# A change to a kernel

A Trainium2 kernel in raw Bass. Each change is traced through the code before it is run; then its result is given, and at the end why.

## The inputs

From the reference program:

~~~python
D_MODEL = 1024
BATCH = 1
SEQ = 512
DEPTH = 1
CHUNK = 64
MEM_LEN = 256
MIX_DIM = D_MODEL
GLA_HEADS = 4
GLA_DV = MIX_DIM // 2 // GLA_HEADS
GLA_DK = GLA_DV // 2
GLA_GATE_RANK = 16
GLA_TAU = 16.0
SB_HEADS = 8
SB_HD = MIX_DIM // 2 // SB_HEADS
SB_BLOCK = 128
MEM_HEADS = 4
MEM_HD = D_MODEL // MEM_HEADS
N_EXPERTS = 32
TOP_K = 4
D_EXPERT = D_MODEL
SWIGLU_LIMIT = 7.0
SWIGLU_ALPHA = 1.702
EXPERT_BLOCK = 128
EPS = 1e-5
Q_G = GLA_HEADS * GLA_DK
V_G = GLA_HEADS * GLA_DV
SB_W = SB_HEADS * SB_HD
IN_SPLITS = (Q_G, Q_G, V_G, GLA_GATE_RANK, V_G, SB_W, SB_W, SB_W)
IN_DIM = sum(IN_SPLITS)
IN_OFFSETS = tuple(int(v) for v in np.cumsum(IN_SPLITS)[:-1])
kernel_name = "hybrid_gla_stickbreak_moe_block"
_drawn_inputs = setup_inputs
def setup_inputs(seed: int = 0) -> dict:
    key = jax.random.key(seed)
    ks = jax.random.split(key, 24)
    def nrm(k, shape, scale):
        return jax.random.normal(k, shape, jnp.float32) * scale
    def gain(k, shape):
        return 1.0 + 0.05 * jax.random.normal(k, shape, jnp.float32)
    L = DEPTH
    return {
        'x': nrm(ks[0], (BATCH, SEQ, D_MODEL), 1.0),
        'mem': nrm(ks[1], (BATCH, MEM_LEN, D_MODEL), 1.0),
        'g_mix': gain(ks[2], (L, D_MODEL)),
        'w_in': nrm(ks[3], (L, D_MODEL, IN_DIM), D_MODEL ** -0.5),
        'w_gla_gate': nrm(ks[4], (L, GLA_GATE_RANK, Q_G), GLA_GATE_RANK ** -0.5),
        'b_gla_gate': nrm(ks[5], (L, Q_G), 0.5),
        'g_gla_head': gain(ks[6], (L, GLA_DV)),
        'w_out': nrm(ks[7], (L, MIX_DIM, D_MODEL), MIX_DIM ** -0.5),
        'g_mem_q': gain(ks[8], (L, D_MODEL)),
        'g_mem_kv': gain(ks[9], (L, D_MODEL)),
        'w_mq': nrm(ks[10], (L, D_MODEL, MEM_HEADS * MEM_HD), D_MODEL ** -0.5),
        'w_mk': nrm(ks[11], (L, D_MODEL, MEM_HEADS * MEM_HD), D_MODEL ** -0.5),
        'w_mv': nrm(ks[12], (L, D_MODEL, MEM_HEADS * MEM_HD), D_MODEL ** -0.5),
        'w_mo': nrm(ks[13], (L, MEM_HEADS * MEM_HD, D_MODEL), (MEM_HEADS * MEM_HD) ** -0.5),
        'g_ffn': gain(ks[14], (L, D_MODEL)),
        'w_router': nrm(ks[15], (L, D_MODEL, N_EXPERTS), D_MODEL ** -0.5),
        'b_router': nrm(ks[16], (L, N_EXPERTS), 0.01),
        'w_gu': nrm(ks[17], (L, N_EXPERTS, D_MODEL, 2 * D_EXPERT), D_MODEL ** -0.5),
        'b_gu': nrm(ks[18], (L, N_EXPERTS, 2 * D_EXPERT), 0.02),
        'w_down': nrm(ks[19], (L, N_EXPERTS, D_EXPERT, D_MODEL), D_EXPERT ** -0.5),
        'b_down': nrm(ks[20], (L, N_EXPERTS, D_MODEL), 0.02),
        'g_final': gain(ks[21], (D_MODEL,)),
    }
def setup_inputs(seed=0):
    import zlib
    import numpy as np
    out = dict(_drawn_inputs(seed))
    spreads = {}
    factors = {'b_gu': 5.846, 'b_down': 6.682}
    for name, (base, spread) in spreads.items():
        noise = np.random.default_rng([zlib.crc32(name.encode()), seed]).standard_normal(out[name].shape)
        drawn = base * np.exp(spread * noise) if base else spread * noise
        out[name] = __import__('jax').numpy.asarray(drawn.astype(out[name].dtype))
    for name, factor in factors.items():
        out[name] = (out[name] * factor).astype(out[name].dtype)
    return out
~~~

## The kernel

This version passes the check below. Parts that the changes do not touch are left out, as marked.

~~~python
from contextlib import ExitStack
import numpy as np
import concourse.bass as bass
from concourse import mybir
F32 = mybir.dt.float32
F32R = mybir.dt.float32r
I32 = mybir.dt.int32
U32 = mybir.dt.uint32
ALU = mybir.AluOpType
ACT = mybir.ActivationFunctionType
AX = mybir.AxisListType
P = 128
T = 512
TT = T // P
D = 1024
KT = D // P
M = 256
MT_ = M // P
# ... lines 19 to 23 left out
MEM_HEADS = 4
E = 32
# ... lines 26 to 36 left out
        self.names, self.bank, self.taker, self.before = [], {}, {}, {}
        self.last, self.next = {}, 0
    def add(self, name, taker, pool=tuple(range(8))):
        b = pool[self.next % len(pool)]
        self.next += 1
        self.before[name] = self.last.get(b)
        self.last[b] = name
        self.names.append(name)
        self.bank[name], self.taker[name] = b, taker
# ... lines 46 to 50 left out
FILL = [
# ... lines 52 to 55 left out
    [("U", 0), ("U", 1), ("rg", 1)], [("U", 2), ("U", 3), ("rg", 2)],
    [("rg", 3)], [("O", 0, 0), ("O", 0, 1)],
    [("O", 1, 0), ("O", 1, 1)], [],
    [], [],
]
DVE_FILL = {"kg", "gz", "U", "rg", "O"}
def plan_banks():
    plan = Banks()
    plan.add(("gcols",), "dve")
    for k in range(KT):
        plan.add(("hT", k), "act" if k % 2 else "dve")
    for j in range(4):
        plan.add(("qs", j), "act" if j % 2 else "dve")
    for j in range(4):
        plan.add(("ks", j), "act" if j % 2 else "dve")
    plan.add(("bgu",), "act")
    for i in range(TT):
        plan.add(("vs", i), "act" if i % 2 else "dve", pool=(6, 7))
    for h in range(SB_HEADS):
# ... lines 75 to 96 stand in the diff
        for hp in range(2):
            plan.add(("sc", i, hp), "act")
    for h in range(MEM_HEADS):
        for mt in range(MT_):
# ... lines 101 to 107 stand in the diff
    for k in range(KT):
        plan.add(("h3T", k), "act" if k % 2 else "dve")
    plan.add(("logitsT",), "dve")
    plan.add(("logits",), "dve")
    plan.add(("ranks",), "dve")
    plan.add(("gatesT",), "dve")
    for i in range(TT):
        for half in range(2):
            plan.add(("bd", i, half), "dve")
    return plan
SB_SEG = [(0, 0, 0), (1, 0, 512), (2, 0, 896), (2, 256, 1152)]
SB_COLS = 1280
def build(nc, x, mem, g_mix, w_in, w_gla_gate, b_gla_gate, g_gla_head, w_out, g_mem_q, g_mem_kv,
          w_mq, w_mk, w_mv, w_mo, g_ffn, w_router, b_router, w_gu, b_gu, w_down, b_down, g_final, out):
    plan = plan_banks()
    rows_dram = nc.dram_tensor("rows_scratch", [T, D], F32).ap()
    acc_dram = nc.dram_tensor("acc_scratch", [T + PADS, D], F32).ap()
    table_dram = nc.dram_tensor("table_scratch", [C * COLS, 2], F32).ap()
    with ExitStack() as ctx:
        def sb(name, shape, dt=F32):
            return ctx.enter_context(nc.sbuf_tensor(name, shape, dt))
        def sem(name):
            return ctx.enter_context(nc.semaphore(name))
# ... lines 131 to 143 stand in the diff
        q_at = nc.sbuf_base
        QGb = sb("QGb", [P, 1024])
# ... lines 146 to 150 left out
        before = sb("before", [P, P])
# ... lines 152 to 156 left out
        gcols = sb("gcols", [P, 4 * KT + 1])
# ... lines 158 to 164 left out
        bgu_rows = MIX[0:E, 0:4, :].rearrange("p a b -> p (a b)")
# ... lines 166 to 176 left out
        vg = VGb[:, :].rearrange("p (i c) -> p i c", i=TT)
        og = VGb[:, :].rearrange("p (i h d) -> p i h d", i=TT, h=4)
        rg = RGb[:, :].rearrange("p (i c) -> p i c", i=TT)
        qg = QGb[:, :].rearrange("p (j t) -> p j t", j=2)
        state = STb[:, :].rearrange("p (c j d) -> p c j d", c=N_CHUNKS, j=2)
# ... lines 182 to 188 stand in the diff
        probs = scratch[:, 0:4096].rearrange("p (i h m) -> p i h m", i=TT, h=MEM_HEADS)
        probsT = scratch[:, 4096:8192].rearrange("p (h m t) -> p h m t", h=MEM_HEADS, m=MT_)
        neg_max = QGb[:, 0:16]
        row_sum = QGb[:, 16:32]
        w_rt = QGb[:, 32:32 + KT * E].rearrange("p (k e) -> p k e", k=KT)
        b_rt = QGb[0:E, 288:289]
        logitsT = STb[0:E, 0:T]
# ... lines 196 to 237 left out
        x_rows = H[0:C, 0:2, :].rearrange("p a b -> p (a b)")
        y_rows = H[0:C, 2:4, :].rearrange("p a b -> p (a b)")
        g_fin = H[:, 4:6, :].rearrange("p a b -> p (a b)")
        fl = MIX[:, :, :].rearrange("p a b -> p (a b)")
        xsT = fl[:, 0:768].rearrange("p (k c) -> p k c", k=KT)
        act_f = fl[:, 768:1152].rearrange("p (k c) -> p k c", k=4)
# ... lines 244 to 249 stand in the diff
        act_lo = nc.alloc_sbuf_tensor_at("act_lo", [P, KT, C], F32R, offset=q_at)
        psum = ctx.enter_context(nc.psum_tensor("psum", [P, 8, 512], F32))
        def bank(name):
            return psum[:, plan.bank[name], :]
# ... lines 254 to 258 left out
        s_mem = sem("mem_rows_loaded")
        s_route_w = sem("router_weights_loaded")
# ... lines 261 to 266 stand in the diff
        s_act = sem("act_step")
        s_dve = sem("dve_step")
# ... lines 269 to 331 left out
        def wait_filled(eng, name):
            eng.wait_ge(s_full, plan.filled(name))
        def wait_emptied(eng, name):
            eng.wait_ge(s_act_took if plan.taker[name] == "act" else s_dve_took, plan.emptied(name))
        def cols(w, a, n=512):
            return w[0, :, a:a + n].rearrange("(k p) c -> p k c", p=P)
        def slot(s):
            return ring[:, s, :].rearrange("p (k c) -> p k c", k=KT)
        LOADS = [
            (0, cols(w_in, QS), None), (1, cols(w_in, KS), None), (2, cols(w_in, VS), None),
# ... lines 342 to 355 stand in the diff
        def chunk_source(e, what):
            if what == "gate0":
# ... lines 358 to 366 left out
        def chunk_place(s, what):
            if what.startswith("down"):
                return ring[:, s, :].rearrange("p (k c) -> p k c", k=4)
            return slot(s)
        block = ctx.enter_context(nc.Block())
        @block.sync
        def _(sp):
            for i in range(TT):
                sp.dma_start(X[:, i, :], x[0, i * P:(i + 1) * P, :]).then_inc(s_x[i], 16)
            for s, src, after in LOADS:
                if after is not None:
                    wait_filled(sp, after)
                sp.dma_start(slot(s), src).then_inc(s_w[s], 16)
            for s, what in ITEM:
                wait_filled(sp, SLOT_FREED[s])
# ... lines 382 to 394 left out
            for i in range(TT):
                sp.dma_start(X[:, i, :], acc_dram[i * P:(i + 1) * P, :]).then_inc(s_x[i], 16)
# ... lines 397 to 401 left out
        def _(pe):
            mm = nc.tensor.matmul
            def begin(name):
                b = plan.before[name]
                if b is not None:
                    wait_emptied(pe, b)
                return bank(name)
            def done(last):
                last.then_inc(s_full, 1)
            def contract(dst, lhs, rhs):
# ... lines 412 to 417 stand in the diff
            done(nc.tensor.transpose(b[:, 0:33], gain_rows, ident[0:33, 0:33]))
            def transpose_rows(stage, src, count):
                for k in range(KT):
                    b = begin((stage, k))
                    for i in range(TT):
                        if k == 0:
                            pe.wait_ge(s_xn, count + i + 1)
                        last = nc.tensor.transpose(b[:, i * P:(i + 1) * P],
                                                   src[:, i, k * P:(k + 1) * P], ident[:, :])
                    done(last)
# ... lines 428 to 430 left out
            for j in range(4):
                wait_slot(pe, 0, 1)
                b = begin(("qs", j))
                done(contract(b, lambda k: slot(0)[:, k, j * P:(j + 1) * P], lambda k: H[:, k, :]))
# ... lines 435 to 448 left out
            def fill(g):
# ... lines 450 to 495 left out
                elif kind == "U":
                    pe.wait_ge(s_kd, 1)
                    wait_emptied(pe, ("vg", 3))
# ... lines 499 to 551 left out
            for name in (("qs", 2), ("qs", 3), ("ks", 2), ("ks", 3), ("vs", 2), ("vs", 3)):
# ... lines 553 to 567 left out
            for f in range(4):
                b = begin(("gT", f))
# ... lines 570 to 588 stand in the diff
                for u in range(2):
                    for mi in range(MT_):
                        k = 2 * kk + u
# ... lines 592 to 621 stand in the diff
                for hp in range(2):
                    b = begin(("sc", i, hp))
                    for u in range(2):
                        h = 2 * hp + u
                        for dt in range(2):
                            last = mm(b[:, u * 256:(u + 1) * 256], lhsT=qmT[:, 2 * h + dt, i * P:(i + 1) * P],
                                      rhs=kmT[:, 2 * h + dt, :], start=dt == 0, stop=dt == 1)
                    done(last)
            pe.wait_ge(s_prob, TT)
            for h in range(MEM_HEADS):
                for mt in range(MT_):
                    b = begin(("pT", h, mt))
# ... lines 634 to 636 left out
                    done(last)
            for name in (("vm", 1, 0), ("vm", 1, 1)):
                wait_emptied(pe, name)
            for h in range(MEM_HEADS):
                for mt in range(MT_):
                    wait_emptied(pe, ("pT", h, mt))
                for dt in range(2):
                    b = begin(("oc", h, dt))
                    for mt in range(MT_):
                        o = h * 256 + dt * P
# ... lines 647 to 655 stand in the diff
            pe.wait_ge(s_route_w, 32)
            b = begin(("logitsT",))
            done(contract(b[0:E, :], lambda k: w_rt[:, k, :], lambda k: H[:, k, :]))
            wait_emptied(pe, ("logitsT",))
            b = begin(("logits",))
# ... lines 661 to 663 left out
            done(last)
            pe.wait_ge(s_picks, 1)
            b = begin(("ranks",))
            for i in range(TT):
                for i2 in range(i + 1):
                    mm(b[:, i * E:(i + 1) * E], lhsT=(before if i2 == i else ones)[:, :],
                       rhs=picks[:, i2, :], start=i2 == 0, stop=i2 == i)
            for i in range(TT):
                last = mm(b[:, TT * E:(TT + 1) * E], lhsT=ones[:, :], rhs=picks[:, i, :], start=i == 0,
# ... lines 673 to 729 left out
        def _(act):
# ... lines 731 to 737 left out
            act.dma_start(w_glr[:, :, :], cols(w_in, GLR, 16)).then_inc(s_small, 16)
# ... lines 739 to 741 left out
            def took(name, ins):
                assert plan.taker[name] == "act"
                ch_took[0] += 1
                assert plan.emptied(name) == ch_took[0], name
                ins.then_inc(s_act_took, 1)
# ... lines 747 to 750 left out
            def norm_rows(base, col):
                for i in range(TT):
                    base(i)
                    ch.link(go(xn[:, i, :], X[:, i, :], ACT.Square, accum_out=ssq[:, col + i:col + i + 1]))
                    ch.link(power_half(rstd[:, col + i:col + i + 1], ssq[:, col + i:col + i + 1], D))
                    go(xn[:, i, :], X[:, i, :], ACT.Copy,
                       scale=rstd[:, col + i:col + i + 1]).then_inc(s_xn, 1)
# ... lines 758 to 761 left out
            def scaled_by_gain(name, dst, gain, k):
                wait_filled(act, name)
                took(name, go(dst, bank(name), ACT.Copy, scale=gcols[:, gain * KT + k:gain * KT + k + 1]))
            wait_emptied(act, ("gcols",))
# ... lines 766 to 770 left out
            for j in (1, 3):
                wait_filled(act, ("ks", j))
# ... lines 773 to 778 left out
            def fill(g):
# ... lines 780 to 801 left out
                elif kind == "rg":
                    if g[1] > 0:
                        wait_emptied(act, ("rg", g[1] - 1))
                    go(silu_t, b, ACT.Exp, scale=-1.0).then_inc(s_rgexp, 1)
                elif kind == "O":
# ... lines 807 to 815 left out
                    if par == 1:
                        cs = slice(16 + 8 * tp, 24 + 8 * tp)
                        ch.link(go(rstd[:, cs], ssq[:, cs], ACT.Ln, bias=eps_col[:, :], scale=1.0 / P))
                        go(rstd[:, cs], rstd[:, cs], ACT.Exp, scale=-0.5).then_inc(s_ogr, 1)
            def sb_log(h):
                act.wait_ge(s_sbz, h + 1)
                if h >= 2:
                    wait_filled(act, ("av", h - 2))
# ... lines 824 to 828 left out
                ch.link(go(w, w, ACT.Exp, scale=-1.0))
                go(w, w, ACT.Ln, bias=one_col[:, :]).then_inc(s_sbln, 1)
            def sb_exp(h):
                act.wait_ge(s_sbsuf, h + 1)
                act.wait_ge(s_sbsp, h + 1)
                b0 = 3 * (h % 2)
                w = sb_w[h % 2]
# ... lines 836 to 841 stand in the diff
                for g in FILL[2 * h]:
                    fill(g)
                sb_exp(h)
                for g in FILL[2 * h + 1]:
# ... lines 846 to 859 stand in the diff
                ch.link(go(mem_junk, mem_rows[:, mi, :], ACT.Square, accum_out=ssq[:, 12 + mi:13 + mi]))
            ch.link(power_half(rstd[:, 12:14], ssq[:, 12:14], D))
            for mi in range(MT_):
                ins = go(mem_rows[:, mi, :], mem_rows[:, mi, :], ACT.Copy, scale=rstd[:, 12 + mi:13 + mi])
                if mi == 0:
                    ch.inc(ins)
# ... lines 866 to 888 stand in the diff
                    b = bank(("sc", i, hp))
                    for u in range(2):
# ... lines 891 to 895 left out
                            ch.inc(ins)
                    took(("sc", i, hp), ins)
# ... lines 898 to 906 stand in the diff
            norm_rows(res2, 8)
            for i in range(TT):
                act.wait_ge(s_xn, 2 * TT + i + 1)
                act.dma_start(rows_dram[i * P:(i + 1) * P, :], xn[:, i, :]).then_inc(s_rowsout, 16)
            for k in range(1, KT, 2):
                scaled_by_gain(("h3T", k), H[:, k, :], 3, k)
# ... lines 913 to 919 left out
            for i in range(TT):
                act.wait_ge(s_x2b, i + 1)
                act.dma_start(acc_dram[i * P:(i + 1) * P, :], X[:, i, :]).then_inc(s_accinit, 16)
            act.dma_start(g_fin, g_final.rearrange("(a d) -> a d", a=1).broadcast_to([P, D]))\
                .then_inc(s_gfin, 16)
            def item(t):
                first = isinstance(t, int)
                for half in range(2):
# ... lines 928 to 931 left out
                    for u in range(2):
                        go(wd_hi[:, 4 * half + 2 * u:4 * half + 2 * u + 2, :],
                           chunk_place(s, "down")[:, 2 * u:2 * u + 2, :], ACT.Copy).then_inc(s_whi, 1)
# ... lines 935 to 937 left out
                    go(sig_h, gate_h, ACT.Exp, scale=-ALPHA).then_inc(s_sig, 1)
                if not first:
                    act.wait_ge(s_yrow, t)
                go(gate_cur, table[:, bass.ds(t, 1), 1], ACT.Copy).then_inc(s_gcur, 1)
# ... lines 942 to 945 left out
                go(y_rows.rearrange("p (a b) -> p a b", a=2), psum[0:C, 6:8, :], ACT.Copy,
                   scale=gate_cur).then_inc(s_yrow, 1)
# ... lines 948 to 959 left out
        def _(dve):
# ... lines 961 to 963 left out
            def took(name, ins):
                assert plan.taker[name] == "dve"
                n_took[0] += 1
                assert plan.emptied(name) == n_took[0], name
                ins.then_inc(s_dve_took, 1)
            def copy_out(name, dst, scale=None):
                wait_filled(dve, name)
                if scale is None:
                    took(name, v.tensor_copy(dst, bank(name)))
                else:
                    took(name, v.tensor_scalar(dst, bank(name), scale, None, ALU.mult))
            wait_filled(dve, ("gcols",))
            took(("gcols",), v.tensor_copy(gcols[:, :], bank(("gcols",))[:, 0:33]))
# ... lines 977 to 995 left out
            def gla_gate(tp):
# ... lines 997 to 999 left out
                for i in (2 * tp, 2 * tp + 1):
                    for h in range(4):
                        c = 16 + 4 * i + h
                        ins = v.scalar_tensor_tensor(og[:, i, h, :], og[:, i, h, :], rstd[:, c:c + 1],
# ... lines 1004 to 1007 left out
            def fill(g):
                if plan.taker[g] != "dve":
                    if g == ("gs", 1):
                        for j in range(2):
                            wait_emptied(dve, ("gs", j))
                        for i in range(2):
                            ins = v.tensor_tensor(kd[:, 2 * i:2 * i + 2, :], kd[:, 2 * i:2 * i + 2, :],
# ... lines 1015 to 1035 left out
                elif kind == "gz":
                    j = g[1]
                    took(g, v.tensor_copy(log_a[:, 2 * j:2 * j + 2, :].rearrange("p i c -> p (i c)"), b))
                    if j == 1:
                        la = log_a.rearrange("p i c -> p (i c)")
                        dve.wait_ge(s_gzln, 1)
                        v.scalar_tensor_tensor(la, la, 0.0, KDb[:, :], ALU.min,
                                               ALU.subtract).then_inc(s_loga, 1)
                elif kind == "U":
# ... lines 1045 to 1048 left out
                    for step in range(4):
# ... lines 1050 to 1054 left out
                        else:
                            for j in range(2):
                                ins = v.scalar_tensor_tensor(
                                    state[:, c, j, :], state[:, c - 1, j, :],
                                    decay[:, j * 8 + c:j * 8 + c + 1], bb[:, j * P:(j + 1) * P],
                                    ALU.mult, ALU.add)
                                if j == 0:
                                    ch.inc(ins)
                        if step == 2:
                            took(prev, ins)
                            dve.wait_ge(s_dve_took, n_took[0])
                            ch.wait()
                        elif step == 3:
                            took(g, ins)
# ... lines 1069 to 1072 left out
                elif kind == "rg":
                    i = g[1]
                    dve.wait_ge(s_rgexp, i + 1)
# ... lines 1076 to 1081 stand in the diff
                for part in range(2):
                    for g in FILL[2 * h + part]:
                        fill(g)
                r = (h % 2) * 64
                wait_filled(dve, ("av", h))
# ... lines 1087 to 1123 stand in the diff
                ch.link(v.reciprocal(row_sum[:, 4 * i:4 * i + 4], row_sum[:, 4 * i:4 * i + 4]))
                v.tensor_tensor(probs[:, i, :, :], probs[:, i, :, :],
                                row_sum[:, 4 * i:4 * i + 4].unsqueeze(2).broadcast_to([P, 4, M]),
                                ALU.mult).then_inc(s_prob, 1)
            for i in range(TT):
                for hp in range(2):
                    wait_filled(dve, ("sc", i, hp))
                    c = 4 * i + 2 * hp
                    v.reduce_max(neg_max[:, c:c + 2],
                                 bank(("sc", i, hp)).rearrange("p (a b) -> p a b", a=2), AX.X,
                                 negate=True).then_inc(s_smax, 1)
                if i > 0:
                    normalize(i - 1)
# ... lines 1137 to 1145 stand in the diff
            dve.wait_ge(s_route_w, 32)
            took(("logitsT",), v.tensor_scalar(logitsT, bank(("logitsT",))[0:E, :], b_rt, None, ALU.add))
            wait_filled(dve, ("logits",))
            took(("logits",), v.tensor_copy(logits.rearrange("p i e -> p (i e)"), bank(("logits",))[:, 0:128]))
# ... lines 1150 to 1153 left out
            v.tensor_single_scalar(neg_v0, top_v[:, :, 0], -1.0, ALU.mult).then_inc(s_negv, 1)
# ... lines 1155 to 1228 left out
            def item(t):
# ... lines 1230 to 1238 left out
                for u in range(2):
                    ins = v.tensor_tensor(xsT[:, 4 * u:4 * u + 4, :],
# ... lines 1241 to 1248 left out
                for half in range(2):
# ... lines 1250 to 1271 left out
                    hi, lo = (a[:, 4 * half:4 * half + 4, :] for a in (act_hi, act_lo))
                    link(v.scalar_tensor_tensor(act_f, lin_h, 1.0, gate_h, ALU.add, ALU.mult))
                    link(v.tensor_copy(hi, act_f))
                    v.tensor_tensor(lo, act_f, hi.bitcast(F32), ALU.subtract).then_inc(s_actT, 1)
# ... lines 1276 to 1285 left out
            for i in range(TT):
                dve.wait_ge(s_fss, i + 1)
                v.scalar_tensor_tensor(xn[:, i, :], X[:, i, :], rstd[:, i:i + 1], g_fin, ALU.mult,
                                       ALU.mult).then_inc(s_fout, 1)
        @block.gpsimd
        def _(pool):
# ... lines 1292 to 1333 left out
            for h in range(SB_HEADS):
                pool.wait_ge(s_sba, h + 1)
                mask(sb_w[h % 2]).then_inc(s_sbam, 1)
# ... lines 1337 to 1343 stand in the diff
            ch.inc(g.iota(tokid, pattern=[[P, TT]], base=0, channel_multiplier=1, **imp))
            ch.link(g.memset(earlier_e, 1.0))
# ... lines 1346 to 1403 left out
~~~

## The check

Each version is built for the chip and then run in the instruction-level simulator with its race detector on. The run must end, and the outputs must be finite and agree with the reference within bounds. A version can fail by a data race, a semaphore race, a deadlock, NaN or inf, wrong values, a read of memory that it has not written, or a refusal by the build. The simulator fills memory that was never written with NaN and refuses most reads of bytes that still belong to an earlier tile.

## Change 1, to the kernel above

~~~diff
--- before.py
+++ after.py
@@ -75,22 +75,22 @@
         for part in (0, 1):
             for g in FILL[2 * h + part]:
                 plan.add(g, "dve" if g[0] in DVE_FILL else "act", pool=(6, 7))
-            if part == 1:
-                plan.add(("av", h), "dve", pool=(6, 7))
+        plan.add(("av", h), "dve", pool=(6, 7))
     for f in range(4):
-        plan.add(("gT", f), "act" if f % 2 else "dve")
+        plan.add(("gT", f), "dve")
     for i in range(TT):
-        for half in range(2):
-            plan.add(("y1", i, half), "dve")
+        plan.add(("y1", i, 0), "dve")
     for kk in range(4):
         plan.add(("mT", kk), "dve")
+    for i in range(TT):
+        plan.add(("y1", i, 1), "dve")
     for c in range(4):
         plan.add(("km", c), "act" if c % 2 else "dve")
     for mi in range(MT_):
         for half in range(2):
             plan.add(("vm", mi, half), "act" if half else "dve")
     for k in range(KT):
-        plan.add(("h2T", k), "act" if k % 2 else "dve")
+        plan.add(("h2T", k), "dve")
     for j in range(8):
         plan.add(("qm", j), "act" if j % 2 else "dve")
     for i in range(TT):
@@ -101,7 +101,7 @@
             plan.add(("pT", h, mt), "act" if mt else "dve")
     for h in range(MEM_HEADS):
         for dt in range(2):
-            plan.add(("oc", h, dt), "act" if dt else "dve")
+            plan.add(("oc", h, dt), "dve")
     for i in range(TT):
         for half in range(2):
             plan.add(("y2", i, half), "dve")
@@ -131,13 +131,16 @@
         ring = sb("ring", [P, 6, 4096])
         scratch = ring[:, 4:6, :].rearrange("p a b -> p (a b)")
         x_at = nc.sbuf_base
+        ring_at = x_at - 4 * 6 * 4096
         X = sb("X", [P, TT, D])
         A = sb("A", [P, 4096])
         h_at = nc.sbuf_base
         H = sb("H", [P, KT, T])
+        mix_at = nc.sbuf_base
         MIX = sb("MIX", [P, KT, T])
         v_at = nc.sbuf_base
         VSb = sb("VSb", [P, 2048])
+        vg_at = nc.sbuf_base
         VGb = sb("VGb", [P, 2048])
         RGb = sb("RGb", [P, 2048])
         STb = sb("STb", [P, 2048])
@@ -182,7 +185,6 @@
         gla_junk = MIX[:, 0, 0:P]
         mem_rows = VSb[:, :].rearrange("p (i d) -> p i d", i=MT_)
         mem_junk = STb[:, 0:D]
-        mT = VGb[:, :].rearrange("p (k m) -> p k m", k=KT)
         kmT = RGb[:, :].rearrange("p (k m) -> p k m", k=KT)
         vm = STb[:, :].rearrange("p (i d) -> p i d", i=MT_)
         qmT = A[:, :].rearrange("p (j t) -> p j t", j=8)
@@ -244,6 +246,11 @@
         gate_h = fl[:, 1536:1920].rearrange("p (k c) -> p k c", k=4)
         lin_h = fl[:, 1920:2304].rearrange("p (k c) -> p k c", k=4)
         sig_h = fl[:, 2304:2688].rearrange("p (k c) -> p k c", k=4)
+        ring_r = nc.alloc_sbuf_tensor_at("ring_split", [P, 6, 4096], F32R, offset=ring_at)
+        H_hi = nc.alloc_sbuf_tensor_at("H_hi", [P, KT, T], F32R, offset=h_at)
+        MIX_lo = nc.alloc_sbuf_tensor_at("MIX_lo", [P, KT, T], F32R, offset=mix_at)
+        mT_hi = nc.alloc_sbuf_tensor_at("mT_hi", [P, KT, M], F32R, offset=vg_at)
+        mT_lo = nc.alloc_sbuf_tensor_at("mT_lo", [P, KT, M], F32R, offset=q_at)
         wd_hi = nc.alloc_sbuf_tensor_at("wd_hi", [P, KT, D], F32R, offset=x_at)
         wd_lo = nc.alloc_sbuf_tensor_at("wd_lo", [P, KT, D], F32R, offset=v_at)
         act_hi = nc.alloc_sbuf_tensor_at("act_hi", [P, KT, C], F32R, offset=h_at + 3 * D * 4)
@@ -261,6 +268,10 @@
         s_bd = sem("b_down_loaded")
         s_gfin = sem("g_final_loaded")
         s_w = [sem(f"ring_slot_loaded_{s}") for s in range(6)]
+        s_chi = sem("chunk_hi_ready")
+        s_clo = sem("chunk_lo_ready")
+        s_ahi = sem("activation_hi_ready")
+        s_alo = sem("mix_tile_lo_ready")
         s_full = sem("psum_bank_filled")
         s_act_took = sem("bank_emptied_by_act")
         s_dve_took = sem("bank_emptied_by_dve")
@@ -342,14 +353,31 @@
             (3, cols(w_in, QG), None),
             (0, cols(w_in, VG), ("qs", 3)), (1, cols(w_in, RG), ("ks", 3)),
             (2, cols(w_out, 0), ("vs", 3)), (3, cols(w_out, 512), ("kg", 3)),
-            (0, cols(w_mk, 0), ("vg", 3)), (1, cols(w_mk, 512), ("rg", 3)),
-            (2, cols(w_mv, 0), ("y1", 3, 0)), (3, cols(w_mv, 512), ("y1", 3, 1)),
-            (0, cols(w_mq, 0), ("km", 1)), (1, cols(w_mq, 512), ("km", 3)),
-            (2, cols(w_mo, 0), ("vm", 1, 0)), (3, cols(w_mo, 512), ("vm", 1, 1)),
+            (4, cols(w_mk, 0), ("av", 7)), (2, cols(w_mk, 512), ("y1", 3, 0)),
+            (3, cols(w_mv, 0), ("y1", 3, 1)), (4, cols(w_mv, 512), ("km", 1)),
+            (2, cols(w_mq, 0), ("km", 3)), (3, cols(w_mq, 512), ("vm", 1, 0)),
+            (2, cols(w_mo, 0), ("qm", 3)), (3, cols(w_mo, 512), ("qm", 7)),
         ]
         LOADED = [sum(s == l[0] for l in LOADS) for s in range(6)]
-        SLOT_FREED = {0: ("qm", 3), 1: ("qm", 7), 2: ("y2", 3, 0), 3: ("y2", 3, 1),
+        SLOT_FREED = {0: ("y2", 3, 0), 1: ("y2", 3, 1), 2: ("y2", 3, 0), 3: ("y2", 3, 1),
                       4: ("oc", 3, 1), 5: ("oc", 3, 1)}
+        SPLITS = {
+            "out0": (2, 2, 0, ("vg", 3)), "out1": (3, 2, 1, ("rg", 3)),
+            "mk0": (4, 1, 5, ("av", 7)), "mk1": (2, 3, 0, ("y1", 3, 0)),
+            "mv0": (3, 3, 1, ("y1", 3, 1)), "mv1": (4, 2, 5, ("km", 1)),
+            "mq0": (2, 4, 0, ("km", 3)), "mq1": (3, 4, 1, ("vm", 1, 0)),
+            "mo0": (2, 5, 0, ("qm", 3)), "mo1": (3, 5, 1, ("qm", 7)),
+        }
+        SPLIT_ORDER = list(SPLITS)
+        def split_count(name, u):
+            return 2 * SPLIT_ORDER.index(name) + u + 1
+        def chunk_part(name, lo):
+            return ring_r[:, SPLITS[name][0 if lo else 2], :].rearrange("p (k c) -> p k c", k=KT)
+        HI_ORDER = ([("mix", 4), ("mix", 5), ("mix", 6)] + [("gT", f) for f in range(4)] + [("mix", 7)]
+                    + [("mT", k) for k in range(KT)] + [("h2T", k) for k in range(KT)]
+                    + [("oc", h, dt) for h in range(MEM_HEADS) for dt in range(2)])
+        def hi_count(name):
+            return HI_ORDER.index(name) + 1
         def wait_slot(eng, s, nth):
             eng.wait_ge(s_w[s], 16 * nth)
         ITEM = [(0, "gate0"), (1, "lin0"), (4, "gate1"), (5, "lin1"), (2, "down0"), (3, "down1")]
@@ -412,6 +440,16 @@
                 for k in range(KT):
                     last = mm(dst, lhsT=lhs(k), rhs=rhs(k), start=k == 0, stop=k == KT - 1)
                 return last
+            def contract_split(dst, lhs, rhs, order=range(KT), before_k=lambda n, k: None, last=True):
+                for n, k in enumerate(order):
+                    before_k(n, k)
+                    for j, (a, b) in enumerate(((0, 0), (0, 1), (1, 0))):
+                        ins = mm(dst, lhsT=lhs(a, k), rhs=rhs(b, k), start=n == 0 and j == 0,
+                                 stop=n == KT - 1 and j == 2)
+                return ins
+            def wait_split(name):
+                pe.wait_ge(s_chi, split_count(name, 1))
+                pe.wait_ge(s_clo, split_count(name, 1))
             pe.wait_ge(s_const, 1)
             pe.wait_ge(s_gain, 80)
             b = begin(("gcols",))
@@ -570,19 +608,20 @@
                 for i in range(TT):
                     last = nc.tensor.transpose(b[:, i * P:(i + 1) * P], og[:, i, f, :], ident[:, :])
                 done(last)
-            def project_out(stage, nth, order):
-                for i in range(TT):
-                    for half in range(2):
-                        wait_slot(pe, 2 + half, nth)
-                        b = begin((stage, i, half))
-                        for n, f in enumerate(order):
-                            last = mm(b, lhsT=MIX[:, f, i * P:(i + 1) * P], rhs=slot(2 + half)[:, f, :],
-                                      start=n == 0, stop=n == KT - 1)
-                        done(last)
-            wait_emptied(pe, ("av", 7))
-            for f in (2, 3):
-                wait_emptied(pe, ("gT", f))
-            project_out("y1", 2, (4, 5, 6, 7, 0, 1, 2, 3))
+            def project_out(stage, i, half, name, order=tuple(range(KT)), before_k=lambda n, k: None):
+                wait_split(name)
+                b = begin((stage, i, half))
+                done(contract_split(b, lambda lo, f: (MIX_lo if lo else H_hi)[:, f, i * P:(i + 1) * P],
+                                    lambda lo, f: chunk_part(name, lo)[:, f, :], order, before_k))
+            def mix_ready(n, f):
+                if f < 4:
+                    wait_emptied(pe, ("gT", f))
+                else:
+                    pe.wait_ge(s_ahi, hi_count(("mix", f)))
+                    pe.wait_ge(s_alo, f - 3)
+            MIX_ORDER = (4, 5, 6, 0, 1, 2, 3, 7)
+            for i in range(TT):
+                project_out("y1", i, 0, "out0", MIX_ORDER, mix_ready)
             pe.wait_ge(s_memn, 1)
             for kk in range(4):
                 b = begin(("mT", kk))
@@ -592,30 +631,36 @@
                         last = nc.tensor.transpose(b[:, u * 256 + mi * P:u * 256 + (mi + 1) * P],
                                                    mem_rows[:, mi, k * P:(k + 1) * P], ident[:, :])
                 done(last)
+            for i in range(TT):
+                project_out("y1", i, 1, "out1", MIX_ORDER)
+            def mem_part(lo):
+                return mT_lo if lo else mT_hi
             wait_emptied(pe, ("mT", 3))
             for c in range(4):
-                wait_slot(pe, c // 2, 3)
+                name = ("mk0", "mk1")[c // 2]
+                wait_split(name)
                 b = begin(("km", c))
                 for u in range(2):
-                    ct = 2 * c + u
-                    last = contract(b[:, u * 256:(u + 1) * 256],
-                                    lambda k: slot(ct // 4)[:, k, (ct % 4) * P:(ct % 4 + 1) * P],
-                                    lambda k: mT[:, k, :])
+                    ct = (2 * c + u) % 4
+                    last = contract_split(b[:, u * 256:(u + 1) * 256],
+                                          lambda lo, k: chunk_part(name, lo)[:, k, ct * P:(ct + 1) * P],
+                                          lambda lo, k: mem_part(lo)[:, k, :])
                 done(last)
             for mi in range(MT_):
                 for half in range(2):
-                    wait_slot(pe, 2 + half, 3)
+                    name = ("mv0", "mv1")[half]
+                    wait_split(name)
                     b = begin(("vm", mi, half))
-                    done(contract(b, lambda k: mT[:, k, mi * P:(mi + 1) * P],
-                                  lambda k: slot(2 + half)[:, k, :]))
+                    done(contract_split(b, lambda lo, k: mem_part(lo)[:, k, mi * P:(mi + 1) * P],
+                                        lambda lo, k: chunk_part(name, lo)[:, k, :]))
             transpose_rows("h2T", xn, TT)
-            for k in (6, 7):
-                wait_emptied(pe, ("h2T", k))
+            wait_emptied(pe, ("h2T", 7))
             for j in range(8):
-                wait_slot(pe, j // 4, 4)
+                name = ("mq0", "mq1")[j // 4]
+                wait_split(name)
                 b = begin(("qm", j))
-                done(contract(b, lambda k: slot(j // 4)[:, k, (j % 4) * P:(j % 4 + 1) * P],
-                              lambda k: H[:, k, :]))
+                done(contract_split(b, lambda lo, k: chunk_part(name, lo)[:, k, (j % 4) * P:(j % 4 + 1) * P],
+                                    lambda lo, k: (MIX_lo if lo else H_hi)[:, k, :]))
             for name in (("qm", 6), ("qm", 7), ("km", 2), ("km", 3)):
                 wait_emptied(pe, name)
             for i in range(TT):
@@ -647,9 +692,10 @@
                         last = mm(b, lhsT=vm[:, mt, o:o + P], rhs=probsT[:, h, mt, :],
                                   start=mt == 0, stop=mt == 1)
                     done(last)
-            for dt in range(2):
-                wait_emptied(pe, ("oc", 3, dt))
-            project_out("y2", 4, tuple(range(KT)))
+            for i in range(TT):
+                for half in range(2):
+                    project_out("y2", i, half, ("mo0", "mo1")[half],
+                                before_k=lambda n, f: wait_emptied(pe, ("oc", f // 2, f % 2)))
             transpose_rows("h3T", xn, 2 * TT)
             for k in (6, 7):
                 wait_emptied(pe, ("h3T", k))
@@ -836,6 +882,19 @@
                 ch.inc(go(w[:, 0:512], psum[:, b0, :], ACT.Exp))
                 go(w[:, 512:SB_COLS].rearrange("p (a b) -> p a b", a=2), psum[:, b0 + 1:b0 + 3, 0:384],
                    ACT.Exp).then_inc(s_sba, 1)
+            def split_hi(name, u):
+                s, nth, hi_slot, before_ = SPLITS[name]
+                wait_slot(act, s, nth)
+                wait_filled(act, before_)
+                go(chunk_part(name, 0)[:, 4 * u:4 * u + 4, :], slot(s)[:, 4 * u:4 * u + 4, :],
+                   ACT.Copy).then_inc(s_chi, 1)
+            def mix_hi(f):
+                wait_filled(act, ("rg", 3))
+                wait_emptied(act, ("av", 2 * (f - 4) + 1))
+                go(H_hi[:, f, :], MIX[:, f, :], ACT.Copy).then_inc(s_ahi, 1)
+            AFTER_LOG = {4: lambda: (split_hi("out0", 0), split_hi("out0", 1)),
+                         5: lambda: (mix_hi(4), mix_hi(5), split_hi("out1", 0)),
+                         6: lambda: (mix_hi(6), split_hi("out1", 1))}
             sb_log(0)
             sb_log(1)
             for h in range(SB_HEADS):
@@ -846,14 +905,15 @@
                     fill(g)
                 if h + 2 < SB_HEADS:
                     sb_log(h + 2)
-            for f in (1, 3):
+                if h in AFTER_LOG:
+                    AFTER_LOG[h]()
+            for f in range(4):
                 wait_filled(act, ("gT", f))
-                took(("gT", f), go(MIX[:, f, :], bank(("gT", f)), ACT.Copy, scale=gcols[:, 4 * KT:4 * KT + 1]))
+                go(H_hi[:, f, :], bank(("gT", f)), ACT.Copy, scale=gcols[:, 4 * KT:4 * KT + 1])\
+                    .then_inc(s_ahi, 1)
+            mix_hi(7)
             wait_filled(act, ("av", 7))
             act.dma_start(mem_rows, mem[0].rearrange("(i p) d -> p i d", p=P)).then_inc(s_mem, 16)
-            wait_filled(act, ("O", 1, 1))
-            act.dma_start(w_rt, w_router[0].rearrange("(k p) e -> p k e", p=P)).then_inc(s_route_w, 16)
-            act.dma_start(b_rt, b_router[0, :].rearrange("(e a) -> e a", a=1)).then_inc(s_route_w, 16)
             act.wait_ge(s_mem, 16)
             wait_filled(act, ("O", 1, 1))
             for mi in range(MT_):
@@ -866,23 +926,44 @@
             ins.then_inc(s_memn, 1)
             def res1(i):
                 act.wait_ge(s_res, i + 1)
-            norm_rows(res1, 4)
-            for c in (1, 3):
+            def split_chunk_hi(name):
+                split_hi(name, 0)
+                split_hi(name, 1)
+            def km_out(c):
                 wait_filled(act, ("km", c))
                 took(("km", c), go(kmT[:, 2 * c:2 * c + 2, :].rearrange("p a b -> p (a b)"),
                                    bank(("km", c)), ACT.Copy))
+            split_chunk_hi("mk0")
+            wait_filled(act, ("mT", 0))
+            for k in range(KT):
+                wait_filled(act, ("mT", k // 2))
+                go(mT_hi[:, k, :], bank(("mT", k // 2))[:, (k % 2) * 256:(k % 2) * 256 + 256], ACT.Copy,
+                   scale=gcols[:, 2 * KT + k:2 * KT + k + 1]).then_inc(s_ahi, 1)
+            split_chunk_hi("mk1")
+            norm_rows(res1, 4)
+            split_chunk_hi("mv0")
+            km_out(1)
+            split_chunk_hi("mv1")
+            km_out(3)
+            split_chunk_hi("mq0")
             for mi in range(MT_):
                 wait_filled(act, ("vm", mi, 1))
                 took(("vm", mi, 1), go(vm[:, mi, 512:1024], bank(("vm", mi, 1)), ACT.Copy))
             wait_filled(act, ("mT", 3))
             for q in range(TT):
                 act.dma_start(bdown[q * E:(q + 1) * E, :], b_down[0]).then_inc(s_bd, 16)
-            for k in range(1, KT, 2):
-                scaled_by_gain(("h2T", k), H[:, k, :], 1, k)
-            wait_filled(act, ("h2T", 7))
+            for k in range(KT):
+                wait_filled(act, ("h2T", k))
+                go(H_hi[:, k, :], bank(("h2T", k)), ACT.Copy, scale=gcols[:, KT + k:KT + k + 1])\
+                    .then_inc(s_ahi, 1)
+            act.dma_start(w_rt, w_router[0].rearrange("(k p) e -> p k e", p=P)).then_inc(s_route_w, 16)
+            act.dma_start(b_rt, b_router[0, :].rearrange("(e a) -> e a", a=1)).then_inc(s_route_w, 16)
+            split_chunk_hi("mq1")
             for j in (1, 3, 5, 7):
                 wait_filled(act, ("qm", j))
                 took(("qm", j), go(qmT[:, j, :], bank(("qm", j)), ACT.Copy, scale=1.0 / 16.0))
+                if j == 5:
+                    split_chunk_hi("mo0")
             for i in range(TT):
                 for hp in range(2):
                     act.wait_ge(s_smax, 2 * i + hp + 1)
@@ -898,9 +979,11 @@
             for h in range(MEM_HEADS):
                 wait_filled(act, ("pT", h, 1))
                 took(("pT", h, 1), go(probsT[:, h, 1, :], bank(("pT", h, 1)), ACT.Copy))
+            split_chunk_hi("mo1")
             for h in range(MEM_HEADS):
-                wait_filled(act, ("oc", h, 1))
-                took(("oc", h, 1), go(MIX[:, 2 * h + 1, :], bank(("oc", h, 1)), ACT.Copy))
+                for dt in range(2):
+                    wait_filled(act, ("oc", h, dt))
+                    go(H_hi[:, 2 * h + dt, :], bank(("oc", h, dt)), ACT.Copy).then_inc(s_ahi, 1)
             def res2(i):
                 act.wait_ge(s_res, TT + i + 1)
             wait_filled(act, ("y2", 0, 0))
@@ -1076,6 +1159,21 @@
                     ch.link(v.tensor_scalar_add(silu_t, silu_t, 1.0))
                     ch.link(v.reciprocal(silu_t, silu_t))
                     took(g, v.tensor_tensor(rg[:, i, :], b, silu_t, ALU.mult))
+            def split_lo(name, u):
+                dve.wait_ge(s_chi, split_count(name, u))
+                s, nth = SPLITS[name][0:2]
+                wait_slot(dve, s, nth)
+                ks = slice(4 * u, 4 * u + 4)
+                v.tensor_tensor(chunk_part(name, 1)[:, ks, :], slot(s)[:, ks, :],
+                                chunk_part(name, 0)[:, ks, :].bitcast(F32), ALU.subtract)\
+                    .then_inc(s_clo, 1)
+            def mix_lo(f):
+                dve.wait_ge(s_ahi, hi_count(("mix", f)))
+                v.tensor_tensor(MIX_lo[:, f, :], MIX[:, f, :], H_hi[:, f, :].bitcast(F32),
+                                ALU.subtract).then_inc(s_alo, 1)
+            AFTER_SOFTPLUS = {4: lambda: (split_lo("out0", 0), split_lo("out0", 1)),
+                              5: lambda: (mix_lo(4), mix_lo(5), split_lo("out1", 0)),
+                              6: lambda: (mix_lo(6), split_lo("out1", 1))}
             sb_softplus(0)
             sb_softplus(1)
             for h in range(SB_HEADS):
@@ -1087,37 +1185,60 @@
                 took(("av", h), v.tensor_copy(MIX[r:r + 64, 4 + h // 2, :], bank(("av", h))[r:r + 64, :]))
                 if h + 2 < SB_HEADS:
                     sb_softplus(h + 2)
-            for f in (0, 2):
-                copy_out(("gT", f), MIX[:, f, :], gcols[:, 4 * KT:4 * KT + 1])
-            def add_residual(stage):
-                for i in range(TT):
-                    for half in range(2):
-                        wait_filled(dve, (stage, i, half))
-                        o = half * 512
-                        ins = v.tensor_tensor(X[:, i, o:o + 512], X[:, i, o:o + 512],
-                                              bank((stage, i, half)), ALU.add)
-                        took((stage, i, half), ins)
+                if h in AFTER_SOFTPLUS:
+                    AFTER_SOFTPLUS[h]()
+            def rest(dst, src, gain, hi, name):
+                dve.wait_ge(s_ahi, hi_count(name))
+                return v.scalar_tensor_tensor(dst, src, gain, hi.bitcast(F32), ALU.mult, ALU.subtract)
+            for f in range(4):
+                wait_filled(dve, ("gT", f))
+                took(("gT", f), rest(MIX_lo[:, f, :], bank(("gT", f)), gcols[:, 4 * KT:4 * KT + 1],
+                                     H_hi[:, f, :], ("gT", f)))
+            mix_lo(7)
+            def add_residual(stage, i, half):
+                wait_filled(dve, (stage, i, half))
+                o = half * 512
+                took((stage, i, half), v.tensor_tensor(X[:, i, o:o + 512], X[:, i, o:o + 512],
+                                                       bank((stage, i, half)), ALU.add))
+                if half == 1:
                     dve.wait_ge(s_dve_took, n_took[0])
                     dve.sem_inc(s_res, 1)
-            add_residual("y1")
+            def split_chunk_lo(name):
+                split_lo(name, 0)
+                split_lo(name, 1)
+            def km_out(c):
+                copy_out(("km", c), kmT[:, 2 * c:2 * c + 2, :].rearrange("p a b -> p (a b)"))
+            for i in range(TT):
+                add_residual("y1", i, 0)
+            split_chunk_lo("mk0")
             for kk in range(4):
                 wait_filled(dve, ("mT", kk))
+                dve.wait_ge(s_ahi, hi_count(("mT", 2 * kk + 1)))
                 for u in range(2):
                     k = 2 * kk + u
-                    ins = v.tensor_scalar(mT[:, k, :], bank(("mT", kk))[:, u * 256:(u + 1) * 256],
-                                          gcols[:, 2 * KT + k:2 * KT + k + 1], None, ALU.mult)
+                    ins = rest(mT_lo[:, k, :], bank(("mT", kk))[:, u * 256:(u + 1) * 256],
+                               gcols[:, 2 * KT + k:2 * KT + k + 1], mT_hi[:, k, :], ("mT", k))
                     if u == 0:
                         ch.inc(ins)
                 took(("mT", kk), ins)
-            for c in (0, 2):
-                copy_out(("km", c), kmT[:, 2 * c:2 * c + 2, :].rearrange("p a b -> p (a b)"))
-            for mi in range(MT_):
-                copy_out(("vm", mi, 0), vm[:, mi, 0:512])
-            for k in range(0, KT, 2):
-                copy_out(("h2T", k), H[:, k, :], gcols[:, KT + k:KT + k + 1])
-            wait_filled(dve, ("h2T", 7))
+            for i in range(TT):
+                add_residual("y1", i, 1)
+            split_chunk_lo("mk1")
+            km_out(0)
+            split_chunk_lo("mv0")
+            km_out(2)
+            split_chunk_lo("mv1")
+            copy_out(("vm", 0, 0), vm[:, 0, 0:512])
+            split_chunk_lo("mq0")
+            copy_out(("vm", 1, 0), vm[:, 1, 0:512])
+            for k in range(KT):
+                wait_filled(dve, ("h2T", k))
+                took(("h2T", k), rest(MIX_lo[:, k, :], bank(("h2T", k)), gcols[:, KT + k:KT + k + 1],
+                                      H_hi[:, k, :], ("h2T", k)))
+            split_chunk_lo("mq1")
             for j in (0, 2, 4, 6):
                 copy_out(("qm", j), qmT[:, j, :], 1.0 / 16.0)
+            split_chunk_lo("mo0")
             def normalize(i):
                 for hp in range(2):
                     wait_emptied(dve, ("sc", i, hp))
@@ -1137,9 +1258,15 @@
             normalize(TT - 1)
             for h in range(MEM_HEADS):
                 copy_out(("pT", h, 0), probsT[:, h, 0, :])
+            split_chunk_lo("mo1")
             for h in range(MEM_HEADS):
-                copy_out(("oc", h, 0), MIX[:, 2 * h, :])
-            add_residual("y2")
+                for dt in range(2):
+                    wait_filled(dve, ("oc", h, dt))
+                    took(("oc", h, dt), rest(MIX_lo[:, 2 * h + dt, :], bank(("oc", h, dt)), 1.0,
+                                             H_hi[:, 2 * h + dt, :], ("oc", h, dt)))
+            for i in range(TT):
+                for half in range(2):
+                    add_residual("y2", i, half)
             for k in range(0, KT, 2):
                 copy_out(("h3T", k), H[:, k, :], gcols[:, 3 * KT + k:3 * KT + k + 1])
             wait_filled(dve, ("logitsT",))
@@ -1337,7 +1464,6 @@
                 if h + 2 < SB_HEADS:
                     mask_softplus(h + 2)
             wait_filled(pool, ("y2", 0, 0))
-            wait_filled(pool, ("y2", 0, 0))
             imp = dict(allow_small_or_imprecise_dtypes=True)
             ch.inc(g.iota(iota_e, pattern=[[1, E]], base=0, channel_multiplier=0, **imp))
             ch.inc(g.iota(iota_o, pattern=[[1, 32]], base=0, channel_multiplier=0, **imp))
~~~

### Trace

1. Hunks in order.
- plan_banks: `av` is added after the part loop; `gT`, `h2T` and `oc` are all taken by dve; the order becomes y1 half 0, mT, y1 half 1.
- `ring_at`, `mix_at`, `vg_at` are added; the `mT` view is removed.
- F32R aliases: `ring_r` (ring), `H_hi` (H), `MIX_lo` (MIX), `mT_hi` (VGb), `mT_lo` [P,8,256] at `q_at`.
- New semaphores `s_chi`, `s_clo`, `s_ahi`, `s_alo`.
- LOADS use slots 2, 3, 4; SLOT_FREED 0 and 1 change; SPLITS and HI_ORDER are added.
- PE: `contract_split`, `wait_split`; y1, km, vm, qm, y2 use hi/lo parts.
- ACT: `split_hi`, `mix_hi`, hi copies; the router DMAs move after the h2T copies.
- DVE: `split_lo`, `mix_lo`, `rest`, reordered evacuations.
- Pool: one duplicate wait is removed.

2. Do the load counts match? Slot 2: VS 1, out0 2, mk1 3, mq0 4, mo0 5. Slot 3: QG 1, out1 2, mv0 3, mq1 4, mo1 5. Slot 4: mk0 1, mv1 2. All agree with SPLITS. `ring_at`: 6·4096 floats of 4 bytes, which matches `4 * 6 * 4096`.

3. Slot reuse. mk1 loads into slot 2 after `("y1",3,0)` is filled, the last reader of the out0 lo part; its hi goes to slot 0 under the same name. mv0 (slots 3, 1) follows `("y1",3,1)`. mv1 (4, 5) follows km 1, the last reader of mk0. mq0 (2, 0) follows km 3. mq1 (3, 1) follows `("vm",1,0)`, the last user of mv0. mo0 follows qm 3, mo1 follows qm 7. `probs` and `probsT`, in slots 4 and 5, are written after sc, which PE issues after `("vm",1,1)`. The Trainium skill, "PSUM — Partial Sum Buffer", states that matmuls complete in program order, so these fills cover the earlier reads.

4. Do hi counts follow ACT's order? ACT increments `s_ahi` for mix 4, 5 (h=5), mix 6 (h=6), gT 0..3, mix 7, mT 0..7 (9..16), h2T (17..24), oc (25..32). This is HI_ORDER. `s_alo`: mix 4→1, 5→2, 6→3, 7→4, equal to `f - 3`. `s_chi` and `s_clo` go out0, out1, mk0, mk1, mv0, mv1, mq0, mq1, mo0, mo1 on both engines, two each.

5. PSUM pairs. Each `rest` waits `s_ahi` for ACT's read of that bank. For mT, `hi_count(("mT", 2*kk+1))` covers both ACT reads before DVE's first. `took` is on DVE's later read, so PE's refill follows both. For the `u == 0` read, it is an earlier read on the same engine.

6. Deadlock in the head loop? At h=4 ACT waits for `("vg",3)`; the FILL rows holding it are left out, but they precede rows 8 and 9. `("rg",3)` is in the printed rows: four two-entry lines end with U0 at row 8 if rows 52 to 55 hold two each, giving rg 1 at row 8, rg 2 at 9, rg 3 at 10 (h=5), O at 11 and 12, and 16 rows in total. `mix_hi(4)` after h=5 finds rg 3 filled and av 1, av 3 emptied. `mix_hi(6)` after h=6 waits av 5. DVE's `mix_lo(4)` after h=5 needs ACT past `sb_log(7)`, which needs av 5 filled and `s_sbz` 8 from PE; the PE lines are left out, and DVE has emptied av 5 by then. No cycle is visible.

7. Deadlock in the middle. Banks rotate by name: gT 4, y1a 4, mT 4, y1b 4, km 4, vm 4, h2T 8, qm 8, from mT on each waiting on the name eight earlier. DVE: y1a adds, `split_lo mk0` (needs av 7, load, ACT after `s_memn`), mT rests. PE mT needs gT emptied; y1b needs y1a emptied. km needs mT emptied and mk1, after y1b adds on DVE. ACT does mk1 hi, then `norm_rows` (needs `s_res` from y1b), then mv0, km 1, mv1, km 3, mq0. DVE's km 2 follows mv0 lo, which needs only y1b. vm half 1 needs mv1 lo, after km 2 emptied. h2T 0..3 need km emptied, 4..7 need vm emptied: ACT takes vm before h2T hi. All acyclic. qm: DVE waits mq1 lo before qm 0; it needs `("vm",1,0)` and ACT past h2T; qm 0..7 banks need only h2T emptied. ACT's mo0 needs qm 3 filled. oc has eight banks, freed by pT. Closed.

8. Overwrites of H and MIX. `H_hi[4]` is written after rg 3 filled; rg appears to be the last reader of H, since of the fills only O follows rg 3; those PE lines are left out. `gla_junk = MIX[:, 0, 0:P]` is written by ACT before its gT copy, which DVE waits on. `mix_lo` is exactly in place. `mT_hi` over `og` follows the mT 0 fill, after the gT transposes.

9. Extent of `mT_lo`. It holds 8·256·4 = 8192 bytes from `q_at`. `QGb` is 1024·4 = 4096 bytes. So k = 4..7 land in the 4096 bytes after QGb, in tensors of left-out lines 146 to 150. The passing `act_lo` at the same offset has C = 768/8 = 96, 3072 bytes, and stayed inside QGb. Whether the next tensor is dead is not printed: five lines lie before `before`, and `KDb` is a name in use whose allocation is not printed. If a 4096-byte GLA buffer follows, nothing live is hit; if constants such as `ident` or `ones` follow, later results are wrong. This stays open.

10. Router DMAs into QGb. `w_rt` covers QGb columns 32..288 and `b_rt` column 288, inside `mT_lo` k = 0, 1. The DMA is issued after ACT waits `("h2T",7)` filled; PE filled it after all km and vm matmuls, the last readers of `mT_lo`. DVE's writes of `mT_lo` precede km through `wait_emptied(pe, ("mT", 3))`. `neg_max` is written after sc. Ordered.

11. Slot 4 and 5 at mk0. The load waits for av 7 filled, and the hi copy for the load and for av 7 filled. `scratch` views in left-out lines (`sb_w`, possibly `log_a`, `silu_t`) live there. DVE's last rg step on `silu_t` precedes O 0,1 and av 5 through bank reuse in pool (6,7); O 1,x is before av 6, whose banks av 6 and av 7 reuse after emptying. `mem_rows` in the passing code used the same gate for VSb, which proves nothing for scratch, but PE's av 7 follows `s_sbam` 8, the last writer of `sb_w`. `gla_gate(1)` touches og, rstd and rg, not visibly scratch.

12. `kmT` over `rg` and `vm` over `mem_junk`: km follows gT, which follows the gating; vm 0 follows `s_memn`. Expert loads to slots 0, 1 wait for y2 3,0 and 3,1, the last readers of the mo hi parts.

13. Legality and precision. DVE writing F32R with a `bitcast(F32)` input and ACT copying to F32R are engine casts, not DMA casts; all DMAs target F32 views. `rest` has one PSUM tensor input. Each group sets start once; km's second group clears bits only after the first is complete. The omitted lo·lo term is second order. In y2, `wait_emptied(oc)` covers both parts through DVE's wait.

14. Weighing. No fault is certain from the printed lines. The open risks, in order: `mT_lo` running 4096 bytes past QGb; F32-named reads of ring, H or VGb bytes after alias writes, which are each preceded by a fresh write under the F32 name (for example by DMA, `probs`, h3T). The riskiest closed access is the router DMA over `mT_lo`, closed by `wait_filled(act, ("h2T", k))` at k = 7. The forecast is a pass, with moderate confidence.

Verdict before the run: it passes the check (chance of passing: 62 in 100).

### Result

The version passed the check.

## Why change 1 passed

A near version failed with a data race:

~~~text
PsumBankConflict: PSUM bank conflict (core 0): DVE READ(psum) and the earlier Activation READ(psum) both use PSUM bank 2, partitions 0-31, and nothing orders them: the earlier instruction is Activation instruction #144 and engine DVE is only synchronized with Activation instructions through #143.
Prior Instruction I-3002 : ACT Activation wait:S[psum_bank_filled]>=67 out=[dt.float32r@mT_hi_52_set+256:[[2048, 128], [1, 256]]] in=[dt.float32@psum_set+1280:[[4096, 128], [1, 256]], 0, dt.float32@gcols_set+17:[[33, 128], [1, 1]], 0] func=ActivationFunctionType.Copy  update:S[activation_hi_ready]++1
[cut]
~~~

From that version to this one:

~~~diff
--- before.py
+++ after.py
@@ -1214,4 +1214,5 @@
             for kk in range(4):
                 wait_filled(dve, ("mT", kk))
+                dve.wait_ge(s_ahi, hi_count(("mT", 2 * kk + 1)))
                 for u in range(2):
                     k = 2 * kk + u
~~~

The riskiest place was the `mT` banks. After the change, both ACT and DVE read each one. Bank `("mT", kk)` holds k = 2kk in columns 0..255 and k = 2kk+1 in columns 256..511. ACT copies the two halves in two instructions, each raising `s_ahi`.

`rest` waits only for `hi_count(("mT", k))`. For `u == 0` that covers ACT's first copy but not its second. `dve.wait_ge(s_ahi, hi_count(("mT", 2 * kk + 1)))` closes the gap, with values 10, 12, 14 and 16.

The near version lacks that line. Its message names I-3002, which writes `mT_hi` at +256 (k = 1) and reads PSUM at +1280 = 2·512 + 256, the upper half of bank 2. DVE was synchronized only through #143, likely the k = 0 copy (`s_ahi` 9). The DVE read is cut from the message; it is likely the `u == 0` `rest` for kk = 0.

The rule comes from the Trainium skill, "PSUM — Partial Sum Buffer": two engines on one bank and quadrant collide, even read against read on disjoint columns. The message agrees.

The `gT`, `h2T` and `oc` banks each get one whole-bank ACT copy, so the wait in `rest` suffices. The passing kernel had only DVE reading `mT`. Neither version was run on a chip.

The trace in hindsight. Step 5 decided it: it named the `2*kk+1` wait as covering both ACT reads.

The row count of step 6 holds. Eight printed entries out of 16 put U0 at row 8, rg 3 at row 10 (h=5) and O at rows 11 and 12, so `mix_hi(4)` after h=5 finds rg 3 filled.

Step 11 is right that O 1,x comes before av 6: row 12 is the first part of h=6.

Steps 6, 8, 9 and 11 rested on left-out lines. The pass settles, in the simulator only, the 4096-byte overrun of `mT_lo` past `QGb` and the reuse of slots 4 and 5.

To carry over. When a change makes ACT and DVE both read one PSUM bank, count ACT's instructions on that bank. Where DVE reads after ACT in the same bank and quadrant, its first read must wait for the last ACT instruction ahead of it there, not only for the one covering the same columns.
